# A change to a kernel

A Trainium2 kernel in raw Bass. Each change is traced through the code before it is run; then its result is given, and at the end why.

## The inputs

From the reference program:

~~~python
D_MODEL = 1024
BATCH = 1
SEQ = 512
DEPTH = 2
DEC_BATCH = 8
DEC_SEQ = 1
PAST_LEN = 4096
PAGE_SIZE = 128
N_EVEN = (DEPTH + 1) // 2
N_ODD = DEPTH // 2
CHUNK = 64
CONV_W = 4
EPS = 1e-6
DN_HEADS = 4
DN_DK = 128
DN_DV = 128
DN_QK = DN_HEADS * DN_DK
DN_V = DN_HEADS * DN_DV
DN_CONV_DIM = 2 * DN_QK + DN_V
SSM_HEADS = 8
SSM_P = 64
SSM_INNER = SSM_HEADS * SSM_P
SSM_GROUPS = 2
SSM_N = 128
SSM_CONV_DIM = SSM_INNER + 2 * SSM_GROUPS * SSM_N
MIX_EVEN = DN_V + SSM_INNER
IN_EVEN = DN_CONV_DIM + 2 * DN_HEADS + DN_V + SSM_INNER + SSM_CONV_DIM + SSM_HEADS
GLA_HEADS = 4
GLA_DK = 128
GLA_DV = 256
GLA_K = GLA_HEADS * GLA_DK
GLA_V = GLA_HEADS * GLA_DV
GLA_LR = 16
GLA_NORMALIZER = 16.0
IN_ODD = 2 * GLA_K + 2 * GLA_V + GLA_LR
PEER_HEADS = 8
PEER_DQ = 256
PEER_NKEYS = 128
PEER_TOPK = 16
PEER_N = PEER_NKEYS * PEER_NKEYS
PEER_BLOCK = 256
kernel_name = "hybrid_gdn_ssd_gla_peer_step"
~~~

The reference program's inputs, by name, type and shape:

~~~text
x_prompt: float32 [1, 512, 1024]
x_sample: float32 [8, 1, 1024]
state_dn_conv: float32 [1, 8, 3, 1536]
state_dn: float32 [1, 8, 4, 128, 128]
state_ssm_conv: float32 [1, 8, 3, 1024]
state_ssm: float32 [1, 8, 8, 64, 128]
state_gla: float32 [1, 8, 4, 128, 256]
ln_mix: float32 [2, 1024]
ln_ffn: float32 [2, 1024]
ln_final: float32 [1024]
w_in_even: float32 [1, 1024, 3600]
w_out_even: float32 [1, 1024, 1024]
dn_conv_w: float32 [1, 4, 1536]
dn_a_log: float32 [1, 4]
dn_dt_bias: float32 [1, 4]
dn_norm_w: float32 [1, 128]
ssm_conv_w: float32 [1, 4, 1024]
ssm_conv_b: float32 [1, 1024]
ssm_a_log: float32 [1, 8]
ssm_dt_bias: float32 [1, 8]
ssm_d: float32 [1, 8]
ssm_norm_w: float32 [1, 512]
w_in_odd: float32 [1, 1024, 3088]
gla_w_gate2: float32 [1, 16, 512]
gla_b_gate: float32 [1, 512]
gla_norm_w: float32 [1, 256]
w_out_odd: float32 [1, 1024, 1024]
peer_w_q: float32 [2, 1024, 2048]
peer_keys1: float32 [2, 8, 128, 128]
peer_keys2: float32 [2, 8, 128, 128]
peer_u: float32 [2, 16384, 1024]
peer_v: float32 [2, 16384, 1024]
~~~

## The kernel

This version passes the check below. Parts that the changes do not touch are left out, as marked.

~~~python
import concourse.bass as bass
from concourse import mybir
from contextlib import ExitStack
P = 128
D = 1024
KD = D // P
NP_TOK = 512
NS_TOK = 8
T = 520
EPS = 1e-6
NKEY = 128
TOPK = 16
PH = 8
NEXP = NKEY * NKEY
NPICK = PH * TOPK
RING = 7
SMALL = 8
DIAGS = 4
# ... lines 19 to 29 left out
BASE = {name: sum(b for _, b in GEMMS[:k]) for k, (name, _) in enumerate(GEMMS)}
NBLOCKS = sum(BLOCKS.values())
S = 4
PAIR_AT = (0, 256)
PAIR_N = (256, 264)
MAXN = 264
TILE_AT = (0, 128, 256, 384, 512)
ROWS = (P, P, P, P, NS_TOK)
# ... lines 38 to 60 stand in the diff
END = 1 << 30
# ... lines 62 to 73 stand in the diff
def step_off(u, i):
    return 5 + i // TOPK_AT[u][1]
def done_off(name, j):
    return (KD * j + KD - 1) // RATE[name]
# ... lines 78 to 85 left out
class Strand:
    def __init__(self, work):
        self.work = work
        self.slot = next(work, END)
    def upto(self, now):
        while self.slot <= now:
            self.slot = next(self.work, END)
def build_program(nc, io):
# ... lines 94 to 97 left out
    with ExitStack() as ctx:
# ... lines 99 to 101 left out
        def sem(name):
            if name not in sems:
                sems[name] = ctx.enter_context(nc.semaphore(name))
            return sems[name]
        xT = sb("xT", [P, KD, T])
# ... lines 107 to 121 left out
        ps = ctx.enter_context(nc.psum_tensor("ps", [P, 8, 512], f32))
        ident = masks[:, IDENT, :]
# ... lines 124 to 129 left out
        ring = sb("ring", [P, RING, 2 * D])
        htok = sb("htok", [P, 3, D])
        otok = sb("otok", [P, D])
        diag = sb("diag", [P, DIAGS, P])
        picked = sb("picked", [P, 2, NPICK], u32)
        gates = sb("gates", [P, 2, NPICK])
        ids = sb("ids", [P, 2, NPICK])
# ... lines 137 to 140 left out
        gated = sb("gated", [P, SMALL])
# ... lines 142 to 184 left out
        def scan_temps(sc):
            return [sc.take(12, P), sc.take(12, P)] + [sc.take(4, P) for _ in range(11)] + \
                [sc.take(4, 512), sc.take(2, P), sc.take(12), sc.take(12), sc.take(12), sc.take(4), sc.take(8)]
        temps = (scan_temps(Region(scratch, SCRATCH)),
                 scan_temps(Region(ring[:, :, :].rearrange("p r d -> p (r d)"), RING * 2 * D)))
# ... lines 190 to 215 left out
        (bt, dm, dl, e_q, e_k, e_b, kc, ko, gatt, qt, kt, qb) = [ok.take(4, P) for _ in range(12)]
# ... lines 217 to 221 left out
        states = [s_gla] + [ok.take(4, 256) for _ in range(3)] + [s_gla]
        og = Region(scratch, SCRATCH)
        sm_gla = [og.take(8, 256) for _ in range(2)]
# ... lines 225 to 264 left out
        side_sel = (pack[:, 0:64], pack[:, 64:128])
        own_head = pack[R64, 128:136]
        own_token = pack[R64, 136:144]
# ... lines 268 to 274 stand in the diff
            return FINAL[p][0:2] if k == 4 else (PAIR_AT[p], PAIR_N[p])
        def norm_slot(k, p):
            if k == 4:
                return lambda off: FINAL[p][3] + off if p < 2 else END - 1
            if k < 2:
                base = E_NORM if k == 0 else E_OUT
                return lambda off: even_slot(p, base + off)
            base = O_NORM if k == 2 else O_OUT[p]
            return lambda off: odd_slot(p, base + off)
        def square_off(k, c):
            return c if k % 2 == 0 else done_off(("even_out", "odd_out")[k // 2], c) + 1
        def even_scan(n):
            return lambda off: even_slot(1, E_SCAN + E_SCAN_LEN * (n % 2) + off) if n > 1 else off
# ... lines 288 to 292 left out
        def odd_scan(n):
            return lambda off: odd_slot(n // 2, O_SCAN + O_SCAN_LEN * (n % 2) + off)
        block = ctx.enter_context(nc.Block())
        @block.sync
        def _(sp):
            n = 0
            for dst, src in ((masks[:, :, :], io["masks"]), (xT[:, :, :], io["xT"]), (ln[:, :, :], io["ln"]),
# ... lines 300 to 315 left out
        def _(pool):
            LAG = RING
            def even(p):
                def at(off):
                    return even_slot(p, off + LAG)
                if p:
                    yield at(E_IN + done_off("even_in", 19))
                    pool.wait_ge(sem("chosen"), 2)
# ... lines 324 to 353 left out
                pool.wait_ge(sem("h_ready"), norm_no(1, p) + 1)
# ... lines 355 to 357 left out
            def odd(p):
                def at(off):
                    return odd_slot(p, off + LAG)
# ... lines 361 to 380 left out
                pool.wait_ge(sem("h_ready"), norm_no(3, p) + 1)
                pool.dma_start(keys, io["keys"][1]).then_inc(sem("keys_loaded"), 16)
            def mixers():
# ... lines 384 to 386 left out
                for p in range(3):
                    yield norm_slot(4, p)(20 + LAG)
                    pool.wait_ge(sem("h_ready"), norm_no(4, p) + 1)
                    c0, n = norm_cols(4, p)
                    pool.dma_start(io["o_y"][:, :, c0:c0 + n], y_out[p]).then_inc(sem("y_stored"), 16)
            pool.iota(iota[:, :], pattern=[[1, TOPK]], base=0, channel_multiplier=0,
# ... lines 393 to 407 stand in the diff
                    elif g >= RING:
                        pool.wait_ge(sem("v_done"), TURNED[g - RING + 1])
                    pool.indirect_dma_start(
                        out=ring[:, g % RING, :], out_offset=None, in_=io["uv"][L],
                        in_offset=bass.IndirectOffsetOnAxis(ap=index, axis=0)).then_inc(sem(f"uv_loaded{g % RING}"), 16)
                    front.upto(g)
            front.upto(END - 1)
# ... lines 415 to 421 left out
        def _(pe):
            def mm(out, lhsT, rhs, start=True, stop=True):
                return pe.matmul(out, lhsT, rhs, start=start, stop=stop)
            def norm(k, p):
                n = norm_cols(k, p)[1]
                yield norm_slot(k, p)(square_off(k, KD - 1) + 1)
                pe.wait_ge(sem("squares_added"), (norm_no(k, p) + 1) * KD)
# ... lines 429 to 437 left out
            def head_sums(out, squares, heads, first=True, final=True):
                for i, h in enumerate(heads):
# ... lines 440 to 443 left out
            def head_rows(outs, n):
                for h, out in enumerate(outs):
                    last = mm(out, ident[0:NS_TOK, h:h + 1].to_broadcast([NS_TOK, P]), root_rows[0:NS_TOK, 0:n])
                last.then_inc(sem("rows_ready"), 1)
            def even_gates(p, i):
                if p and i == 0:
                    pe.wait_ge(sem("htok_ready"), 2)
                rows = NS_TOK if i == 2 else P
                for c in range(KD):
                    last = mm(ps[0:rows, 4, 16 * i:16 * i + 16], hT[:, c, i * P:i * P + rows], small_w[:, c, :],
# ... lines 454 to 466 left out
            def gemm(name, p, slot, off, norm):
                n = PAIR_N[p]
                yield slot(p, off)
                pe.wait_ge(sem("h_ready") if norm is not None else sem("mix_ready"),
                           norm_no(norm, p) + 1 if norm is not None else 2 * (name == "odd_out") + p + 1)
                for j in range(BLOCKS[name]):
                    b = FIRST_BLOCK[name, p] + j
                    for c in range(KD):
                        if (KD * j + c) % RATE[name] == 0:
                            yield slot(p, off + (KD * j + c) // RATE[name])
# ... lines 477 to 489 left out
            def scan_even(n):
# ... lines 491 to 512 left out
                for h in range(4):
                    last = mm(ps[:, E, h * P:(h + 1) * P], beta[:, n, h:h + 1].to_broadcast([P, P]), ident)
# ... lines 515 to 682 left out
            def scan_odd(n):
# ... lines 684 to 705 left out
                for h in range(4):
                    last = pe.transpose(ps[:, 6, h * P:(h + 1) * P], kc[:, h, :], ident)
                last.then_inc(sem("gatt_mm"), 1)
                def added(c):
# ... lines 710 to 717 left out
                added(0)
# ... lines 719 to 724 left out
                added(1)
                yield slot(14)
                pe.wait_ge(sem("s_ready"), 4 * n + 2)
                added(2)
                yield slot(16)
                pe.wait_ge(sem("s_ready"), 4 * n + 3)
                added(3)
# ... lines 732 to 740 left out
            def sample_odd():
                def slot(off):
                    return odd_slot(1, O_SAMPLE + off + 2)
# ... lines 744 to 746 left out
                for q in range(4):
                    if q:
                        pe.wait_ge(sem("gla_states_new"), q)
                    for b in range(2):
                        for h in range(4):
                            if h % 2 == 0:
                                yield slot(1 + 9 * q + 2 * b + h // 2)
                            for k in range(2):
                                o = (h * 2 + k) * P
                                last = mm(ps[:, 2 + 2 * b + o // 512, o % 512:o % 512 + P],
                                          oproj[:, 8 + 2 * h + k, 256 + 2 * q + b:256 + 2 * q + b + 1].to_broadcast([P, P]),
                                          ident)
# ... lines 759 to 768 left out
            def odd(p):
# ... lines 770 to 772 left out
                pe.wait_ge(sem("htok_ready"), (4, 6)[p])
# ... lines 774 to 801 left out
            def mixers():
                pe.wait_ge(sem("params"), 16 * NLOADS)
                pe.wait_ge(sem("eps_ready"), 1)
                for layer in (even, odd):
                    for p in range(2):
                        yield from layer(p)
# ... lines 808 to 814 stand in the diff
                    pe.wait_ge(sem("keys_loaded"), 16 * (2 * L + p + 1))
                    name = f"query{L}"
# ... lines 817 to 826 stand in the diff
                        for k in range(2 * PH):
                            if k % 4 == 0:
                                yield topk_slot(u, k // 4)
                            if t == S:
                                last = mm(ps[:, 4, 0:NKEY], zq[:, k, :], keys[:, k, :], k == 0, k == 2 * PH - 1)
                                continue
                            last = mm(ps[0:rows, 4 + k // 4, (k % 4) * P:(k % 4 + 1) * P], query[:, k, at:at + rows], keys[:, k, :])
                        last.then_inc(sem("score_mm"), 1)
                    if t != S:
                        yield topk_slot(u, 5)
                        pe.wait_ge(sem("score_ready"), score_no(u))
                        for c in range(KD):
                            last = pe.transpose(ps[:, 4 + c // 4, (c % 4) * P:(c % 4 + 1) * P], hT[:, c, at:at + P], ident)
                        if t == 2:
                            for c in range(KD):
                                last = pe.transpose(ps[0:NS_TOK, 6 + c // 4, (c % 4) * P:(c % 4 + 1) * P],
                                                    hT[:, c, 256:264], ident)
                        last.then_inc(sem("htok_mm"), 1)
                    if t == S:
                        yield topk_slot(u, 7)
                        pe.wait_ge(sem("halves_ready"), L + 1)
# ... lines 848 to 850 left out
                        yield topk_slot(u, 13)
                        pe.wait_ge(sem("chosen"), u + 1)
                        for side in range(2):
# ... lines 854 to 861 stand in the diff
                last.then_inc(sem("spread"), 1)
# ... lines 863 to 900 stand in the diff
        def _(act):
            def f(out, in_, func, **k):
                return act.activation(out, in_, func, **k)
            def square(k, p, c):
                c0, n = norm_cols(k, p)
                q = norm_no(k, p)
                if k == 4:
                    act.wait_ge(sem("added"), FINAL[p][2])
# ... lines 909 to 915 stand in the diff
            def root(k, p):
                n = norm_cols(k, p)[1]
                act.wait_ge(sem("ssq_ready"), norm_no(k, p) + 1)
                f(nrt[:, 0:n], ps[:, 2, 0:n], ACT.Sqrt, scale=1.0 / D, bias=eps[:, 0:1]).then_inc(sem("root_ready"), 1)
# ... lines 920 to 926 left out
            def copy(name, p, j, dst):
                b = FIRST_BLOCK[name, p] + j
                act.wait_ge(sem("gemm_done"), b + 1)
                f(dst, ps[:, 2 + b % 2, 0:PAIR_N[p]], ACT.Copy).then_inc(sem("gemm_free"), 1)
            def first_scores(h):
                act.wait_ge(sem("score_mm"), score_no(0, h))
                f(score[:, 2 * h:2 * h + 2, :].rearrange("p k i -> p (k i)"),
                  ps[:, 4 + h % 4, 0:2 * P], ACT.Copy).then_inc(sem("score_ready"), 1)
            def query_copies(L, p, slot, off):
                for j in range(2 * PH):
                    yield slot(p, off + done_off(f"query{L}", j) + 1)
                    if p and j == 0:
                        for name, count in ((("even_stored", 64),), (("gla_chunk_stored0", 32), ("gla_chunk_stored1", 32)))[L]:
                            act.wait_ge(sem(name), count)
                    copy(f"query{L}", p, j, query[:, j, 0:PAIR_N[p]])
                    if L == 0 and p == 0 and j >= 4 and j % 2 == 0:
                        first_scores(j // 2 - 2)
                if L == 0 and p == 0:
# ... lines 945 to 959 left out
            def scan_even(n):
# ... lines 961 to 970 left out
                for l in range(1, LEVELS):
                    yield slot(12 + 3 * (l - 1))
                    act.wait_ge(sem(f"vt_mm{q}"), 6 * m + l)
                    f(vt, bank4(A), ACT.Copy).then_inc(sem(f"vt_ready{q}"), 1)
                yield slot(29)
                act.wait_ge(sem(f"end_mm{q}"), 4 * m + 1)
                f(wt, bank4(E), ACT.Copy, scale=-1.0).then_inc(sem(f"end_copied{q}"), 1)
                yield slot(30)
                act.wait_ge(sem(f"end_mm{q}"), 4 * m + 2)
                f(vn, bank4(A), ACT.Copy).then_inc(sem(f"end_copied{q}"), 1)
            def even(p):
                n = PAIR_N[p]
                yield from norm(0, p)
                for j in range(28):
                    yield even_slot(p, E_IN + done_off("even_in", j) + 1)
                    if j < 20:
# ... lines 987 to 991 left out
                        if p:
                            f(ends[:, j, :], ps[:, 2 + b % 2, 253:264], ACT.Copy)
                        else:
                            f(hist[:, j, :], ps[:, 2 + b % 2, 253:256], ACT.Copy)
# ... lines 996 to 1043 left out
            def scan_odd(n):
# ... lines 1045 to 1053 left out
                f(vtok, ps[:, 3:5, :].rearrange("p b (v i) -> p (b v) i", v=4), ACT.Copy).then_inc(sem("vtok_ready"), 1)
            def odd(p):
# ... lines 1056 to 1063 left out
                f(glrT[0:16, 0:n], ps[0:16, 4, 0:n], ACT.Copy).then_inc(sem("glr_ready"), 1)
# ... lines 1065 to 1092 left out
            def mixers():
                act.wait_ge(sem("params"), 16 * NLOADS)
                act.wait_ge(sem("eps_ready"), 1)
                for layer in (even, odd):
                    for p in range(2):
                        yield from layer(p)
# ... lines 1099 to 1105 stand in the diff
                        act.wait_ge(sem("zeroed"), L + 1)
                        f(zq_own, query[:, :, 256:264], ACT.Copy).then_inc(sem("padded"), 1)
                    yield topk_slot(u, 4)
                    if u:
                        act.wait_ge(sem("score_mm"), score_no(u))
                        act.wait_ge(sem("chosen"), u)
                    if t == S:
                        f(s_score, ps[:, 4, 0:NKEY], ACT.Copy).then_inc(sem("score_ready"), 1)
                    elif u:
                        f(score.rearrange("p (b k) i -> p b (k i)", b=4), ps[:, 4:8, :], ACT.Copy).then_inc(sem("score_ready"), 1)
                    if t != S:
# ... lines 1117 to 1127 stand in the diff
                    act.wait_ge(sem("best_diff"), u + 1)
                    v = s_diff[R64] if t == S else diff
                    f(v, v, ACT.Exp).then_inc(sem("best_exp"), 1)
# ... lines 1131 to 1139 stand in the diff
                    act.wait_ge(sem("gelu_done"), g + 1)
                    gate = tail_gate[:, k:k + 1] if t == S else gates[:, HSLOT[t], k:k + 1]
                    f(gated[:, s:s + 1], act_v[:, s:s + 1], ACT.Copy, scale=gate).then_inc(sem("gated"), 1)
                    if not ASIDE[g]:
                        act.wait_ge(sem("gated"), g + 1)
                        d = TURNED[g]
                        if d >= DIAGS:
                            act.wait_ge(sem("v_done"), d - DIAGS + 1)
                        if t == S:
                            dst, src = diag[:, d % DIAGS, 0:NS_TOK], oneh[:, k * NS_TOK:(k + 1) * NS_TOK]
                        else:
                            dst, src = diag[:, d % DIAGS, :], ident
# ... lines 1152 to 1164 stand in the diff
            tt, stt, tsc, cp = dve.tensor_tensor, dve.scalar_tensor_tensor, dve.tensor_scalar, dve.tensor_copy
            SUB, ADD, MUL = ALU.subtract, ALU.add, ALU.mult
            scale = float(P) ** -0.5
            def signal(name):
# ... lines 1169 to 1174 left out
            def add_square(k, p, c):
                n = norm_cols(k, p)[1]
                dve.drain()
                dve.wait_ge(sem("squares_ready"), norm_no(k, p) * KD + c + 1)
                if c == 0:
                    cp(nacc[:, 0:n], nsq[:, 0, 0:n]).then_inc(sem("squares_added"), 1)
                else:
                    tt(nacc[:, 0:n], nacc[:, 0:n], nsq[:, c % 2, 0:n], ADD).then_inc(sem("squares_added"), 1)
            def scale_rows(k, p):
                c0, n = norm_cols(k, p)
                slot = norm_slot(k, p)
                off = square_off(k, KD - 1) + 3
                yield slot(off)
                dve.wait_ge(sem("root_ready"), norm_no(k, p) + 1)
# ... lines 1189 to 1193 left out
                for c in range(KD):
                    if c == 4:
                        yield slot(off + 1)
                    last = stt(out[:, c, 0:n], xT[:, c, c0:c0 + n], ln[:, k, c:c + 1], nrt[:, 0:n], MUL, MUL)
# ... lines 1198 to 1204 left out
            def residual(name, p, k):
                c0, n = PAIR_AT[p], PAIR_N[p]
                slot = norm_slot(k, p)
                for j in range(KD):
# ... lines 1209 to 1211 left out
                    x = xT[:, j, c0:c0 + n]
                    tt(x, ps[:, 2 + b % 2, 0:n], x, ADD).then_inc(sem("gemm_free"), 1)
# ... lines 1214 to 1218 left out
            def conv_block(p, j):
# ... lines 1220 to 1225 left out
                for s in range(1, 4):
                    if s > 1 or p:
                        dve.drain()
                    last = stt(y, x[:, 3 - s:259 - s], conv_w[:, j, 3 - s:4 - s], y, MUL, ADD)
                last.then_inc(sem("conv_done"), 1)
            def conv_sample():
# ... lines 1232 to 1234 left out
                dve.wait_ge(sem("chosen"), 2)
                tt(acc_c, x_new, wcol(3), MUL)
                cp(tail_c.rearrange("p k n -> p n k"), ends[:, :, 0:3])
                for k in range(3):
                    tt(tmp_c, buf_c[:, k], wcol(k), MUL)
                    dve.drain()
                    tt(acc_c, acc_c, tmp_c, ADD)
                    cp(new_c[:, k], x_new if k == 2 else buf_c[:, k + 1])
                    dve.drain()
                tt(conv[:, :, 256:264], acc_c, conv_b[:, :].rearrange("p (n a) -> p n a", a=1).to_broadcast([P, 20, NS_TOK]), ADD)
# ... lines 1245 to 1255 left out
            def gates_even(p):
# ... lines 1257 to 1263 left out
                tt(g_raw[:, r], g_raw[:, r], small_b[:, :].rearrange("p (a c) -> p a c", a=1).to_broadcast([P, count, 16]), ADD)
# ... lines 1265 to 1566 left out
            def sample_odd():
# ... lines 1568 to 1572 left out
                for q in range(4):
# ... lines 1574 to 1582 left out
                    for b in range(2):
                        yield slot(5 + 9 * q + b)
                        dve.wait_ge(sem("gla_rows"), q + 1)
                        for h in range(4):
                            s = sm_gla[q % 2][:, b * 4 + h, :]
                            o = 256 + 2 * q + b
                            stt(s, ps[:, 2 + 2 * b + h // 2, (h % 2) * 256:(h % 2) * 256 + 256], oproj[:, 4 + h, o:o + 1], s, MUL, ADD)
# ... lines 1590 to 1620 left out
            def mixers():
                for c, v in enumerate((EPS, P * EPS, 1.0)):
# ... lines 1623 to 1627 left out
                for c, (low, high) in enumerate(((float(P), 1.0), (P * EPS, EPS), (1.0 / P, 1.0 / 256))):
                    dve.memset(eps[:, 3 + c:4 + c], high)
                dve.drain()
                for c, (low, high) in enumerate(((float(P), 1.0), (P * EPS, EPS), (1.0 / P, 1.0 / 256))):
# ... lines 1632 to 1639 left out
            def kept_sums(R, H):
                rows, heads = R.stop, H.stop - H.start
                v = topv[R, 2 * H.start:2 * H.stop].rearrange("p (h s) a -> p h s a", s=2)
                for a, b, n in KEPT:
                    at = ROW_AT[a]
                    tt(cand[R, H, at:at + (b - a) * n].rearrange("p h (a b) -> p h a b", b=n),
                       v[:, :, 0, a:b].rearrange("p h (a b) -> p h a b", b=1).to_broadcast([rows, heads, b - a, n]),
                       v[:, :, 1:2, 0:n].to_broadcast([rows, heads, b - a, n]), ADD)
            def place(step, R, H):
                rows, heads = R.stop, H.stop - H.start
# ... lines 1650 to 1653 left out
                full, full4 = [rows, heads * TOPK, TOPK], [rows, heads, TOPK, TOPK]
                def each(v):
                    return v[R].rearrange("p (k a) -> p k a", k=1)
                if step == 0:
                    cp(posf[R, H], bestj[R, H])
                    tt(first_of[R, H], of[:, :, 0, :], each(row_at_high).to_broadcast([rows, heads, TOPK]), ADD)
                elif step in (1, 8):
# ... lines 1661 to 1663 left out
                elif step == 2:
                    tt(e4, e4, first_of[R, H].rearrange("p h (k a) -> p h k a", k=1).to_broadcast(full4), MUL)
                elif step == 3:
                    dve.reduce_max(ids[R, 0, cols], e, axis=X)
                elif step == 4:
                    cp(posu[R, H], ids[R, 0, cols].rearrange("p (h k) -> p h k", k=TOPK))
                elif step == 5:
                    tsc(posu[R, H], posu[R, H], 7, None, ALU.logical_shift_right)
                elif step == 6:
                    cp(row_of[R, H], posu[R, H])
                elif step == 7:
                    i0 = ids[R, 0, cols].rearrange("p (h k) -> p h k", k=TOPK)
                    stt(i0, row_of[R, H], -float(NKEY), i0, MUL, ADD)
                    tt(posf[R, H], posf[R, H], row_of[R, H], SUB)
                elif step == 9:
                    tt(e4, e4, of[:, :, 1:2, :].to_broadcast(full4), MUL)
# ... lines 1680 to 1686 stand in the diff
                    dve.wait_ge(sem("score_ready"), score_no(u))
                if i < 80:
                    part, k = divmod(i, 16)
                    src, vals, idx = score[R, k, :], topv[R, k, :], topi[R, k, :]
                elif 82 <= i < 122:
                    part, k = divmod(i - 82, 8)
# ... lines 1693 to 1699 left out
                elif part == 1:
                    dve.max_index(idx[:, 0:8], vals[:, 0:8], src)
                elif part == 2:
                    dve.match_replace(out=src, in_to_replace=vals[:, 0:8], in_values=src, imm_value=-3e38)
                elif part == 3:
                    dve.max(vals[:, 8:16], src)
                elif part == 4:
                    dve.max_index(idx[:, 8:16], vals[:, 8:16], src)
                elif i == 80:
                    cp(topf[R], topi[R])
                elif i == 81:
                    kept_sums(R, slice(0, PH))
                elif i == 122:
                    tt(diff[R], bests[R], bests[R, :, 0:1].to_broadcast([rows, PH, TOPK]), SUB)\
                        .then_inc(sem("best_diff"), 1)
                elif i < 134:
                    place(i - 123, R, slice(0, PH))
                elif i == 134:
                    stt(picked[R, HSLOT[t], :], ids[R, 0, :], float(NKEY), ids[R, 1, :], MUL, ADD)
                elif i == 135:
                    dve.wait_ge(sem("best_exp"), u + 1)
                    dve.reduce_sum(ssum[R], diff[R], axis=X)
                elif i == 136:
# ... lines 1723 to 1729 stand in the diff
                    dve.sem_inc(sem("chosen"), 1)
            def best16(vals, idx, src):
                dve.max(vals[:, 0:8], src)
                dve.drain()
# ... lines 1734 to 1741 left out
            def first_choice(h):
                dve.wait_ge(sem("score_ready"), score_no(0, h + GROUP - 1))
                halves, heads = slice(2 * h, 2 * h + 2 * GROUP), slice(h, h + GROUP)
                for src, vals, idx, span in ((score, topv, topi, halves), (cand, bests, bestj, heads)):
                    rows = range(span.start, span.stop)
                    for k in rows:
                        dve.max(vals[:, k, 0:8], src[:, k, :])
                    dve.drain()
                    for k in rows:
                        dve.max_index(idx[:, k, 0:8], vals[:, k, 0:8], src[:, k, :])
                    dve.drain()
                    for k in rows:
                        dve.match_replace(out=src[:, k, :], in_to_replace=vals[:, k, 0:8], in_values=src[:, k, :], imm_value=-3e38)
                    dve.drain()
                    for k in rows:
                        dve.max(vals[:, k, 8:16], src[:, k, :])
                    dve.drain()
                    for k in rows:
# ... lines 1760 to 1771 left out
                stt(picked[:, 0, cols], ids[:, 0, cols], float(NKEY), ids[:, 1, cols], MUL, ADD).then_inc(sem("first_picked"), 1)
            def sample_choice(u, L):
# ... lines 1774 to 1780 left out
                dve.wait_ge(sem("halves_mm"), L + 1)
                cp(s_side[R64], ps[R64, 6, 0:4 * TOPK].rearrange("p (s f a) -> p s f a", s=2, f=2))
                dve.drain()
                tt(s_cand[R64], s_side[R64, 0, 0, :].rearrange("p (a b) -> p a b", b=1).to_broadcast([64, TOPK, TOPK]),
                   s_side[R64, 1, 0:1, :].to_broadcast([64, TOPK, TOPK]), ADD)
# ... lines 1786 to 1790 left out
                for side, (op, by) in enumerate(((ALU.logical_shift_right, 4), (ALU.bitwise_and, 15))):
# ... lines 1792 to 1802 left out
                stt(s_id[R64, 0, :], s_id[R64, 0, :], float(NKEY), s_id[R64, 1, :], MUL, ADD)
# ... lines 1804 to 1813 left out
                       s_id[R64, side:side + 1, :].to_broadcast([64, PH, TOPK]),
                       own_head.rearrange("p (h a) -> p h a", a=1).to_broadcast([64, PH, TOPK]), MUL)
                signal("chosen")
# ... lines 1817 to 1828 stand in the diff
                        yield from sample_choice(u, L)
                        continue
                    if u == 0:
# ... lines 1832 to 1838 left out
            def add_v(g):
                u = [v for v in range(len(UNITS)) if FIRST[v] <= g][-1]
                weight = gated[:, g % SMALL:g % SMALL + 1]
                dve.wait_ge(sem("gated"), g + 1)
                if SUMMED[g] == SUMMED[FIRST[u]]:
                    if u:
                        dve.wait_ge(sem("out_mm"), u)
                    last = tsc(otok[:, :], ring[:, g % RING, D:2 * D], weight, None, MUL)
                else:
                    dve.wait_ge(sem("side_done"), SUMMED[g])
                    last = stt(otok[:, :], ring[:, g % RING, D:2 * D], weight, otok[:, :], MUL, ADD)
                last.then_inc(sem("side_done"), 1)
            def join_out(u):
                dve.wait_ge(sem("v_done"), TURNED[FIRST[u + 1]])
                dve.wait_ge(sem("side_done"), SUMMED[FIRST[u + 1]])
                x = otok.rearrange("p (b i) -> p b i", b=2)
                tt(x, x, ps[:, 0:2, :], ADD).then_inc(sem("otok_ready"), 1)
# ... lines 1856 to 1880 stand in the diff
                    else:
                        h = htok[:, HSLOT[t], :]
                    dve.wait_ge(sem(f"uv_loaded{g % RING}"), 16 * (g // RING + 1))
                    x = ring[:, g % RING, 0:D]
# ... lines 1885 to 1895 stand in the diff
            add_out(len(UNITS) - 1)
            front.upto(END - 1)
INPUTS = dict(
    masks=(P, NMASK, P), xT=(P, KD, T), ln=(P, 5, KD), conv_w=(P, 20, 4), conv_b=(P, 20), small_w=(P, KD, 16),
# ... lines 1900 to 1902 left out
    keys0=(P, 16, NKEY), keys1=(P, 16, NKEY), weights=(NBLOCKS, P, D),
    uv0=(NEXP, 2 * D), uv1=(NEXP, 2 * D))
# ... lines 1905 to 1907 left out
def constant_masks():
# ... lines 1909 to 1911 left out
    for l in range(LEVELS):
        s = 1 << l
        m.append((r // (2 * s) == c // (2 * s)) & (r // s < c // s))
    m.append((r // GC == c // GC) & (c >= r))
# ... lines 1916 to 1925 left out
def kernel(**inp):
# ... lines 1927 to 1931 left out
    def rows(w):
        return w.reshape(KD, P, -1).transpose(1, 0, 2)
    def blocks(w):
        return w.reshape(KD, P, -1, P).transpose(2, 1, 0, 3).reshape(-1, P, D)
# ... lines 1936 to 1945 left out
    ins = dict(
        masks=constant_masks(),
        pack=packing(),
        xT=x.T.reshape(KD, P, T).transpose(1, 0, 2),
# ... lines 1950 to 1953 left out
        small_w=rows(np.concatenate([a_in, dt_in, b_in], axis=1)),
        glr_w=rows(glr),
# ... lines 1956 to 1983 left out
    y = r["out_o_y"].transpose(2, 1, 0).reshape(T, D)
# ... lines 1985 to 1992 left out
~~~

## The check

Each version is built for the chip and then run in the instruction-level simulator with its race detector on. The run must end, and the outputs must be finite and agree with the reference within bounds. A version can fail by a data race, a semaphore race, a deadlock, NaN or inf, wrong values, a read of memory that it has not written, or a refusal by the build. The simulator fills memory that was never written with NaN and refuses most reads of bytes that still belong to an earlier tile.

## Change 1, to the kernel above

~~~diff
--- before.py
+++ after.py
@@ -38,23 +38,38 @@
 ORDER = [(name, p) for names in (("even_in", "even_out", "query0"), ("odd_in", "odd_out", "query1"))
          for p in range(2) for name in names]
 FIRST_BLOCK = {k: sum(BLOCKS[n] for n, _ in ORDER[:i]) for i, k in enumerate(ORDER)}
-UNITS = [(0, t) for t in (0, 1, 2, 3, S)] + [(1, t) for t in (0, 1, 2, S, 3)]
-SAMPLE = (4, 8)
+UNITS = [(L, t) for L in range(2) for t in range(4)]
+CHOICES = [(L, t) for L in range(2) for t in (0, 1, 2, 3, S)]
+SAMPLE = (4, 9)
+SAMPLE_FROM, SAMPLE_STEP = 72, 7
+def picks(t):
+    order = []
+    for k in range(NPICK):
+        i, rest = divmod(k - SAMPLE_FROM, SAMPLE_STEP)
+        if t == 3 and rest == 0 and 0 <= i < NS_TOK:
+            order.append((S, i))
+        order.append((t, k))
+    return order
+PICKS = [picks(t) for _, t in UNITS]
+COUNT = [len(order) for order in PICKS]
+FIRST = [sum(COUNT[:u]) for u in range(len(UNITS) + 1)]
+SAMPLE_G = [[FIRST[4 * L + 3] + PICKS[3].index((S, i)) for i in range(NS_TOK)] for L in range(2)]
 KEPT = ((0, 1, 16), (1, 4, 8), (4, 8, 4), (8, 16, 1))
 ROW_AT = [0, 16, 24, 32, 40, 44, 48, 52] + list(range(56, 64))
 NCAND = 64
 COUNT = [NS_TOK if t == S else NPICK for _, t in UNITS]
 FIRST = [sum(COUNT[:u]) for u in range(len(UNITS) + 1)]
-SHARE = {0: "00211111", 1: "11123100", 2: "01221112", 3: "22100000", 5: "01221111", 6: "11222100"}
+SHARE = {0: "11211111", 1: "11123100", 2: "01221112", 3: "22100000", 4: "01221111", 5: "11222100"}
 WHICH = ((), (2,), (1, 3), (1, 2, 3), (0, 1, 2, 3))
-ASIDE = [u in SHARE and 0 < k < COUNT[u] - 1 and k % 4 in WHICH[int(SHARE[u][k // 16])]
-         for u in range(len(UNITS)) for k in range(COUNT[u])]
+ASIDE = [t != S and u in SHARE and 0 < k < NPICK - 1 and k % 4 in WHICH[int(SHARE[u][k // 16])]
+         for u in range(len(UNITS)) for t, k in PICKS[u]]
 SUMMED = [sum(ASIDE[:g]) for g in range(len(ASIDE) + 1)]
 TURNED = [g - n for g, n in enumerate(SUMMED)]
 HAS_ASIDE = [any(ASIDE[FIRST[u]:FIRST[u + 1]]) for u in range(len(UNITS))]
 HSLOT = (0, 1, 0, 1, 2)
-HTOK = [4 * L + (1, 2, 3, 4, 3)[t] for L, t in UNITS]
-BEFORE = {u: [v for v in range(u) if HSLOT[UNITS[v][1]] == HSLOT[UNITS[u][1]]][-1:] for u in range(len(UNITS))}
+HTOK = [4 * L + (1, 2, 3, 4, 3)[t] for L, t in CHOICES]
+ENDS = [SAMPLE_G[L][-1] + 1 if t == S else FIRST[4 * L + t + 1] for L, t in CHOICES]
+BEFORE = [[ENDS[v] for v in range(w) if HSLOT[CHOICES[v][1]] == HSLOT[CHOICES[w][1]]][-1:] for w in range(len(CHOICES))]
 GROUP = 2
 def score_no(u, h=PH - 1):
     return h + 1 if u == 0 else PH + u
@@ -62,12 +77,13 @@
 EVEN_B, ODD_A, ODD_B = 0, 260, 521
 RATE = {"even_in": 6, "even_out": 6, "query0": 6, "odd_in": 4, "odd_out": 4, "query1": 4}
 LEAD = 2
+SPREAD_LEAD = 3
 TOPK_AT = [(-1, 1, -1), (0, 4, 127), (211, 5, 255), (256, 5, 383), (290, 6, 511),
-           (438, 2, 519), (521, 5, 647), (739, 6, 775), (777, 6, 903), (793, 3, 911)]
+           (438, 2, 519), (521, 5, 647), (739, 6, 775), (777, 4, 903), (820, 6, 960)]
 def even_slot(p, off):
     return min(EVEN_B + off, FIRST[2] - 1) if p else -1
 def odd_slot(p, off):
-    return min(ODD_B + off, FIRST[7] - 1) if p else min(ODD_A + off, FIRST[5] - 1)
+    return min(ODD_B + off, FIRST[6] - 1) if p else min(ODD_A + off, FIRST[4] - 1)
 def topk_slot(u, off):
     at, _, limit = TOPK_AT[u]
     return -1 if u == 0 else min(at + off, limit)
@@ -268,7 +284,7 @@
         row_at, row_at_high = pack[:, 144:160], pack[:, 160:176]
         fin = Region(keep, KEEP)
         y_out = [fin.take(KD, n) for n in (256, 128, 136)]
-        FINAL = ((0, 256, 7, 784), (256, 128, 8, 908), (384, 136, 10, END - 1))
+        FINAL = ((0, 256, 6, 784), (256, 128, 7, 908), (384, 136, 8, END - 1))
         def norm_no(k, p):
             return 8 + p if k == 4 else 4 * (k // 2) + 2 * p + k % 2
         def norm_cols(k, p):
@@ -393,15 +409,15 @@
                       allow_small_or_imprecise_dtypes=True).then_inc(sem("iota_ready"), 1)
             front = Strand(mixers())
             front.upto(-1)
-            for u, (L, t) in enumerate(UNITS):
-                if t == S:
-                    pool.wait_ge(sem("tail_chosen"), L + 1)
-                elif u:
-                    pool.wait_ge(sem("chosen"), u + 1)
-                for k in range(COUNT[u]):
-                    g = FIRST[u] + k
+            for u, (L, unit) in enumerate(UNITS):
+                if u:
+                    pool.wait_ge(sem("chosen"), 5 * L + unit + 1)
+                for j, (t, k) in enumerate(PICKS[u]):
+                    g = FIRST[u] + j
                     if u == 0 and k % (GROUP * TOPK) == 0:
                         pool.wait_ge(sem("first_picked"), k // (GROUP * TOPK) + 1)
+                    if t == S:
+                        pool.wait_ge(sem("tail_chosen"), L + 1)
                     index = tail_pick[:, k:k + 1] if t == S else picked[:, HSLOT[t], k:k + 1]
                     if g >= RING and ASIDE[g - RING]:
                         pool.wait_ge(sem("side_done"), SUMMED[g - RING + 1])
@@ -808,7 +824,7 @@
                 for p in range(3):
                     yield from norm(4, p)
             def choice():
-                for u, (L, t) in enumerate(UNITS):
+                for u, (L, t) in enumerate(CHOICES):
                     rows, p = ROWS[t], t >= 2
                     at = TILE_AT[t] - PAIR_AT[p]
                     yield topk_slot(u, 0)
@@ -817,10 +833,10 @@
                     pe.wait_ge(sem("gemm_free"), FIRST_BLOCK[name, int(p)] + BLOCKS[name])
                     if u:
                         pe.wait_ge(sem("htok_ready"), max(HTOK[0:u]))
-                    if u and UNITS[u - 1][1] == S:
-                        pe.wait_ge(sem("tail_chosen"), UNITS[u - 1][0] + 1)
+                    if u and CHOICES[u - 1][1] == S:
+                        pe.wait_ge(sem("tail_chosen"), CHOICES[u - 1][0] + 1)
                     if t == 1 and L:
-                        pe.wait_ge(sem("dotted"), FIRST[u - 1])
+                        pe.wait_ge(sem("dotted"), SAMPLE_G[0][-1] + 1)
                     if t == S:
                         pe.wait_ge(sem("padded"), L + 1)
                     if u:
@@ -854,8 +870,12 @@
                             last = mm(ps[:, 7, side * NS_TOK:(side + 1) * NS_TOK], ids[R64, side, :], own_token)
                         last.then_inc(sem("tail_mm"), 1)
             def spread(L, b):
+                if b == 0:
+                    pe.wait_ge(sem("tail_chosen"), L + 1)
+                    pe.wait_ge(sem("htok_ready"), HTOK[5] if L == 0 else HTOK[9])
+                    pe.wait_ge(sem("root_ready"), norm_no(3, 0) + 1 if L == 0 else norm_no(4, 1) + 1)
                 if b >= 2:
-                    pe.wait_ge(sem("dotted"), FIRST[SAMPLE[L]] + b - 1)
+                    pe.wait_ge(sem("dotted"), SAMPLE_G[L][b - 2] + 1)
                 for h in range(2):
                     last = mm(ps[:, 4 + 2 * (b % 2) + h, :], ident[0:NS_TOK, b:b + 1].to_broadcast([NS_TOK, P]),
                               htok[0:NS_TOK, 2, 512 * h:512 * h + 512])
@@ -863,38 +883,36 @@
             front, choose = Strand(mixers()), Strand(choice())
             front.upto(-1)
             choose.upto(-1)
-            for u, (L, t) in enumerate(UNITS):
-                if t == S:
-                    pe.wait_ge(sem("tail_chosen"), L + 1)
-                    pe.wait_ge(sem("htok_ready"), max(HTOK[0:u + 2]))
-                    spread(L, 0)
-                    spread(L, 1)
+            for u, (L, unit) in enumerate(UNITS):
                 front.upto(FIRST[u] + LEAD - 1)
                 choose.upto(FIRST[u] + LEAD - 1)
                 if u:
                     pe.wait_ge(sem("added"), u)
-                for k in range(COUNT[u]):
-                    g = FIRST[u] + k
-                    if t == S and k + 2 < NS_TOK:
-                        spread(L, k + 2)
+                for j, (t, k) in enumerate(PICKS[u]):
+                    g = FIRST[u] + j
+                    if g + SPREAD_LEAD in SAMPLE_G[L]:
+                        spread(L, SAMPLE_G[L].index(g + SPREAD_LEAD))
                     if not ASIDE[g]:
                         pe.wait_ge(sem("weighed"), TURNED[g + 1])
                         d = TURNED[g] % DIAGS
                         for h in range(2):
                             if t == S:
-                                out, weight = ps[0:NS_TOK, h, :], diag[:, d, 0:NS_TOK]
+                                out, weight, n = ps[0:NS_TOK, 2 + h, :], diag[:, d, 0:NS_TOK], NS_TOK
                             else:
-                                out, weight = ps[:, h, :], diag[:, d, :]
-                            last = mm(out, weight, ring[:, g % RING, D + 512 * h:D + 512 * h + 512], k == 0, k == COUNT[u] - 1)
+                                out, weight, n = ps[:, h, :], diag[:, d, :], NPICK
+                            last = mm(out, weight, ring[:, g % RING, D + 512 * h:D + 512 * h + 512], k == 0, k == n - 1)
                         last.then_inc(sem("v_done"), 1)
-                    if k < COUNT[u] - 1:
+                    if j < COUNT[u] - 1:
                         front.upto(min(g + LEAD, FIRST[u + 1] - 1))
                         choose.upto(min(g + LEAD, FIRST[u + 1] - 1))
                 pe.wait_ge(sem("otok_ready"), u + 1)
-                rows = ROWS[t]
                 for c in range(KD):
-                    out = ps[:, 0, c * rows:(c + 1) * rows] if t == S else ps[:, c // 4, (c % 4) * P:(c % 4 + 1) * P]
-                    last = pe.transpose(out, otok[0:rows, c * P:(c + 1) * P], ident[0:rows, 0:rows])
+                    last = pe.transpose(ps[:, c // 4, (c % 4) * P:(c % 4 + 1) * P], otok[:, c * P:(c + 1) * P], ident)
+                if unit == 3:
+                    pe.wait_ge(sem("sample_out"), L + 1)
+                    for c in range(KD):
+                        last = pe.transpose(ps[:, 2, c * NS_TOK:(c + 1) * NS_TOK], htok[0:NS_TOK, 2, c * P:(c + 1) * P],
+                                            ident[0:NS_TOK, 0:NS_TOK])
                 last.then_inc(sem("out_mm"), 1)
             front.upto(END - 1)
         @block.scalar
@@ -909,7 +927,7 @@
                 elif k % 2:
                     act.wait_ge(sem("gemm_free"), FIRST_BLOCK[("even_out", "odd_out")[k // 2], p] + c + 1)
                 elif k:
-                    act.wait_ge(sem("added"), (2, 5)[p])
+                    act.wait_ge(sem("added"), (2, 4)[p])
                 if q * KD + c > 1:
                     act.wait_ge(sem("squares_added"), q * KD + c - 1)
                 f(nsq[:, c % 2, 0:n], xT[:, c, c0:c0 + n], ACT.Square).then_inc(sem("squares_ready"), 1)
@@ -1099,7 +1117,7 @@
                 for p in range(3):
                     yield from norm(4, p)
             def choice():
-                for u, (L, t) in enumerate(UNITS):
+                for u, (L, t) in enumerate(CHOICES):
                     rows = ROWS[t]
                     if t == S:
                         yield topk_slot(u, 0)
@@ -1117,11 +1135,11 @@
                         yield topk_slot(u, 6)
                         act.wait_ge(sem("htok_mm"), HTOK[u])
                         for v in BEFORE[u]:
-                            act.wait_ge(sem("dotted"), FIRST[v + 1])
+                            act.wait_ge(sem("dotted"), v)
                         last = f(htok[:, HSLOT[t], :].rearrange("p (b i) -> p b i", b=2), ps[:, 4:6, :], ACT.Copy)
                         if t == 2:
                             for v in BEFORE[SAMPLE[L]]:
-                                act.wait_ge(sem("dotted"), FIRST[v + 1])
+                                act.wait_ge(sem("dotted"), v)
                             last = f(htok[0:NS_TOK, HSLOT[S], :].rearrange("p (b i) -> p b i", b=2), ps[0:NS_TOK, 6:8, :], ACT.Copy)
                         last.then_inc(sem("htok_ready"), 1)
                     yield topk_slot(u, 10 if t == S else step_off(u, 122))
@@ -1131,9 +1149,9 @@
             front, choose = Strand(mixers()), Strand(choice())
             front.upto(-1)
             choose.upto(-1)
-            for u, (L, t) in enumerate(UNITS):
-                for k in range(COUNT[u]):
-                    g = FIRST[u] + k
+            for u, (L, unit) in enumerate(UNITS):
+                for j, (t, k) in enumerate(PICKS[u]):
+                    g = FIRST[u] + j
                     s = g % SMALL
                     act.wait_ge(sem("dotted"), g + 1)
                     f(act_v[:, s:s + 1], pre[:, s:s + 1], ACT.Gelu_apprx_tanh).then_inc(sem("gelu_done"), 1)
@@ -1152,13 +1170,15 @@
                         f(dst, src, ACT.Copy, scale=gated[:, s:s + 1]).then_inc(sem("weighed"), 1)
                     front.upto(g)
                     choose.upto(g)
+                    if g == SAMPLE_G[L][-1] + 3:
+                        act.wait_ge(sem("v_done"), TURNED[SAMPLE_G[L][-1] + 1])
+                        f(htok[0:NS_TOK, 2, :].rearrange("p (b i) -> p b i", b=2), ps[0:NS_TOK, 2:4, :], ACT.Copy)\
+                            .then_inc(sem("sample_out"), 1)
                 if HAS_ASIDE[u]:
                     continue
                 act.wait_ge(sem("v_done"), TURNED[FIRST[u + 1]])
-                if u:
-                    act.wait_ge(sem("out_mm"), u)
-                rows = ROWS[t]
-                f(otok[0:rows].rearrange("p (b i) -> p b i", b=2), ps[0:rows, 0:2, :], ACT.Copy).then_inc(sem("otok_ready"), 1)
+                act.wait_ge(sem("out_mm"), u)
+                f(otok.rearrange("p (b i) -> p b i", b=2), ps[:, 0:2, :], ACT.Copy).then_inc(sem("otok_ready"), 1)
             front.upto(END - 1)
         @block.vector
         def _(dve):
@@ -1680,7 +1700,7 @@
                 elif step == 10:
                     dve.reduce_sum(ids[R, 1, cols], e, axis=X)
             def topk_step(u, i):
-                L, t = UNITS[u]
+                L, t = CHOICES[u]
                 rows = ROWS[t]
                 R = slice(0, rows)
                 if i == 0:
@@ -1723,7 +1743,7 @@
                     dve.reciprocal(ssum[R], ssum[R])
                 elif i == 137:
                     for v in BEFORE[u]:
-                        dve.wait_ge(sem("gated"), FIRST[v + 1])
+                        dve.wait_ge(sem("gated"), v)
                     tt(gates[R, HSLOT[t], :].rearrange("p (h k) -> p h k", h=PH), diff[R],
                        ssum[R].rearrange("p (h a) -> p h a", a=1).to_broadcast([rows, PH, TOPK]), MUL)
                 elif i == 138:
@@ -1817,12 +1837,12 @@
                 yield topk_slot(u, 14)
                 dve.wait_ge(sem("tail_mm"), L + 1)
                 for v in BEFORE[u]:
-                    dve.wait_ge(sem("gated"), FIRST[v + 1])
+                    dve.wait_ge(sem("gated"), v)
                 cp(tail_pick[:, :], ps[:, 7, 0:NS_TOK])
                 cp(tail_gate[:, :], ps[:, 7, NS_TOK:2 * NS_TOK])
                 signal("tail_chosen")
             def choice():
-                for u, (L, t) in enumerate(UNITS):
+                for u, (L, t) in enumerate(CHOICES):
                     if u == 0:
                         dve.wait_ge(sem("iota_ready"), 1)
                     if t == S:
@@ -1856,25 +1876,19 @@
             def add_out(u):
                 dve.wait_ge(sem("out_mm"), u + 1)
                 t = UNITS[u][1]
-                x = xT[:, :, TILE_AT[t]:TILE_AT[t] + ROWS[t]]
-                if t == S:
-                    y = ps[:, 0, 0:KD * NS_TOK].rearrange("p (c b) -> p c b", c=KD)
-                else:
-                    y = ps[:, 0:2, :].rearrange("p b (c i) -> p (b c) i", c=4)
-                tt(x, x, y, ADD).then_inc(sem("added"), 1)
+                x = xT[:, :, TILE_AT[t]:TILE_AT[t] + P]
+                last = tt(x, x, ps[:, 0:2, :].rearrange("p b (c i) -> p (b c) i", c=4), ADD)
+                if t == 3:
+                    x = xT[:, :, TILE_AT[S]:TILE_AT[S] + NS_TOK]
+                    last = tt(x, x, ps[:, 2, 0:KD * NS_TOK].rearrange("p (c b) -> p c b", c=KD), ADD)
+                last.then_inc(sem("added"), 1)
             front, choose = Strand(mixers()), Strand(choice())
             front.upto(-1)
             choose.upto(-1)
-            for u, (L, t) in enumerate(UNITS):
-                if t != S:
-                    dve.wait_ge(sem("htok_ready"), HTOK[u])
-                if t == S:
-                    if ASIDE[FIRST[u] - 2]:
-                        add_v(FIRST[u] - 2)
-                    if HAS_ASIDE[u - 1]:
-                        join_out(u - 1)
-                for k in range(COUNT[u]):
-                    g = FIRST[u] + k
+            for u, (L, unit) in enumerate(UNITS):
+                dve.wait_ge(sem("htok_ready"), HTOK[5 * L + unit])
+                for j, (t, k) in enumerate(PICKS[u]):
+                    g = FIRST[u] + j
                     if t == S:
                         dve.wait_ge(sem("spread"), L * NS_TOK + k + 1)
                         h = ps[:, 4 + 2 * (k % 2):6 + 2 * (k % 2), :]
@@ -1885,11 +1899,11 @@
                     if t == S:
                         x = x.rearrange("p (b i) -> p b i", b=2)
                     stt(x, x, 1.0, h, MUL, MUL, accum_out=pre[:, g % SMALL:g % SMALL + 1]).then_inc(sem("dotted"), 1)
-                    if g >= 2 and ASIDE[g - 2] and not (t == S and k == 0):
+                    if g >= 2 and ASIDE[g - 2]:
                         add_v(g - 2)
-                    if k == 0 and u and t != S and HAS_ASIDE[u - 1]:
+                    if j == 0 and u and HAS_ASIDE[u - 1]:
                         join_out(u - 1)
-                    if k == 1 and u:
+                    if j == 1 and u:
                         add_out(u - 1)
                     front.upto(g)
                     choose.upto(g)
~~~

### Trace

1. The diff, hunk by hunk.
 - Constants: UNITS becomes 8 token tiles; CHOICES keeps ten entries; PICKS, SAMPLE_G, ENDS and a first definition of COUNT and FIRST are new; SHARE, ASIDE, HTOK and BEFORE are re-keyed.
 - TOPK_AT, the `odd_slot` limits and FINAL get new numbers.
 - Pool: one loop over PICKS, with `tail_chosen` awaited inside it; touches `ring` and `uv_loaded{g % RING}`.
 - PE choice loop and `spread`: CHOICES, `dotted`, banks 4 to 7.
 - PE main loop: sample sums go to banks 2 and 3; a new wait on `sample_out`; sample transposes go to bank 2.
 - ACT: `added` thresholds, BEFORE values, the copy of banks 2:4 to `htok` slot 2, `sample_out`.
 - DVE: `topk_step`, `sample_choice`, `add_out` with a second add, and the main loop on `j`.

2. Constants, as they run top to bottom. `PICKS = [picks(t) for _, t in UNITS]`: for t = 0, 1, 2 there are 128 entries; for t = 3, eight (S, i) are inserted at k = 72 + 7i, so 136. The first `COUNT = [len(order) for order in PICKS]` is 128,128,128,136,128,128,128,136, and the first FIRST is 0,128,256,384,520,648,776,904,1040.
 SAMPLE_G uses that FIRST. The index of (S, i) in PICKS[3] is 72 + 8i, so SAMPLE_G[0] = 456, 464, ..., 512 and SAMPLE_G[1] = 976, 984, ..., 1032.

3. Do those tables survive? Below KEPT and NCAND two context lines remain: `COUNT = [NS_TOK if t == S else NPICK for _, t in UNITS]` and `FIRST = [sum(COUNT[:u]) for u in range(len(UNITS) + 1)]`. UNITS has no S now, so COUNT is 128 eight times and FIRST becomes 0,128,256,384,512,640,768,896,1024. SAMPLE_G keeps the older base. ASIDE is built from PICKS and has 1040 entries, so SUMMED and TURNED count the 136-long units. TOPK_AT limits 519, 647, 775 and 903 also fit the older FIRST (520 - 1 and so on).

4. Loops with real numbers. Every engine uses `for j, (t, k) in enumerate(PICKS[u])` with `g = FIRST[u] + j`. Unit 3 runs g = 384 .. 519. Unit 4 starts at `FIRST[4]` = 512. So g = 512 .. 519 occur twice on Pool, PE, ACT and DVE. Unit 7 runs 896 .. 1031.
 Could this fail while the program is built? The highest index used is TURNED[1032], within 1041 entries, so Python raises nothing.

5. Does the ring stand the repeat? Slot of 512 is 512 % 7 = 1, and 519 % 7 = 1 as well.
 In unit 3 Pool loads g = 519 into slot 1 after the wait for g - RING = 512: `v_done` at TURNED[513], or `side_done`. Entry 512 of `ASIDE` is the sample pick (S, 7), which `t != S` keeps from being aside, so the `v_done` branch is taken.
 Next on the Pool queue comes unit 4, j = 0: `pool.wait_ge(sem("chosen"), 5 * L + unit + 1)` with L = 1, unit 0, value 6. Choice 5 has TOPK_AT (438, 2, 519), and its step 138 falls at 438 + 5 + 69 = 512, so DVE signals `chosen` around its first g = 512, before it has dotted 519.
 Then g = 512 again: `ASIDE[505]` is false, so the wait is `v_done` at TURNED[506]. That value was passed long ago, as the 519 load itself needed TURNED[513].

6. So the second load of g = 512 writes `ring[:, 1, :]` with no wait on anything that used row 519. Nothing orders it after the first DMA's landing, after the DVE `stt(x, x, ...)` on slot 1 at g = 519, or after the PE matmul that reads its second half. The Trainium skill's DMA page states that two DMAs through the same engine are not ordered in their writes, and that the completion semaphore is the ordering available. Pool waits on no `uv_loaded`. These are unordered accesses to SBUF bytes.
 The following repeats do the same: 513 goes to slot 2, last filled by the first g = 513, with only TURNED[507] as its guard.

7. Semaphores along the way. DVE at unit 3, g = 519 waits `uv_loaded1` for 16 * (74 + 1) = 1200. Slot 1 receives its 75th load from 519 and its 76th from the second 512, both possibly in flight, so sixteen increments may come from a mix. That is also a semaphore hazard from the same cause.
 DVE at unit 4, g = 512 waits only 16 * 74 = 1184, already met, so its dot may read the slot before the new row lands.

8. PSUM at the same boundary. `join_out(3)` waits `v_done` for TURNED[FIRST[4]] = TURNED[512], but unit 3 goes on accumulating into `ps[:, h, :]` until g = 519, which is TURNED[520]. DVE runs it after its unit 4 dot, whose own wait was already met. The eight last matmuls into banks 0 and 1 may therefore still run while DVE reads those banks. The Trainium skill on PSUM calls that a bank collision.

9. ACT in unit 4: `act.wait_ge(sem("dotted"), g + 1)` with g = 512 asks for 513, while `dotted` has reached at least 520 from unit 3. ACT can read `pre` before DVE writes it. All later waits keyed on g run eight counts early.

10. The end of layer 1. ACT signals when `g == SAMPLE_G[L][-1] + 3`. For L = 0 that is 515, reached in unit 3, so `sample_out` gets 1. For L = 1 it is 1035, while unit 7 ends at 1031. PE's `pe.wait_ge(sem("sample_out"), L + 1)` with 2 is never met. The run would hang there if it got so far, which is half a run after step 5.

11. Remaining places, briefly. Sample sums in banks 2 and 3 share with GEMM blocks (`2 + b % 2`); norm traffic there also uses bank 2. The odd `front` work starts at 521 for p = 1, after the 515 copy, and `spread(L, 0)` waits on `root_ready`. That arrangement looks separated in layer 0. The last sample row's `tail_gate` use waits on BEFORE, with ENDS 513 for w = 4. No earlier fault than unit 4 appears in the printed lines.

12. Weighing. The stale COUNT and FIRST give certain failure. First met is the boundary of units 3 and 4: ring slot 1 rewritten with no order, and banks 0 and 1 read while matmuls write. The `uv_loaded1` mix accompanies it, and the hang on `sample_out` lies at the end of layer 1. With the race detector on, the expected first report is a data race.

Verdict before the run: it fails with a data race (chance of passing: 2 in 100).

### Result

The version failed with a data race.

~~~text
RaceCondition: Single-core race (core 0)
WRITE(ring) without proper synchronization with prior op WRITE(ring) that updates uv_loaded1 to 1200, but this WRITE only waited on uv_loaded1 >= 1184. Both are SDMA packets (numbered per (queue, engine) ring, over the whole run, in the order their producers registered them): prior is packets on SWDGE queue 0 (qPoolDynamic) engines 0,1,2,3,4,5,6,7,8,9,10,11,12,13,14,15 (#531 on engine 0); current is packets on SWDGE queue 0 (qPoolDynamic) engines 0,1,2,3,4,5,6,7,8,9,10,11,12,13,14,15 (#532 on engine 0): same ring (engine 0), but no packet from #531 up to (not including) #532 carries DMB or WB, [cut]
Prior Instruction I-2636 :  PL DMACopy out=[dt.float32@ring_set+2048:[[14336, 128], [1, 2048]]] in=[dt.float32@in_uv0_set:[[2048, 16384], [1, 2048]], dt.uint32@picked_set+255:[[256, 128], [1, 1]], R[Pool_last_index_2634]] queue=qPoolDynamic mode=Copy oob_is_err=True cce_op=AluOpType.bypass single_packet=False ant_dge_precooked=False  update:S[uv_loaded1]+=16
Current Instruction I-2641 :  PL DMACopy out=[dt.float32@ring_set+2048:[[14336, 128], [1, 2048]]] in=[dt.float32@in_uv1_set:[[2048, 16384], [1, 2048]], dt.uint32@picked_set:[[256, 128], [1, 1]], R[Pool_last_index_2639]] queue=qPoolDynamic mode=Copy oob_is_err=True cce_op=AluOpType.bypass single_packet=False ant_dge_precooked=False  update:S[uv_loaded1]+=16
~~~

## Trying a fix

Steps 3 and 6 found this: the stale `COUNT` and `FIRST` make g = 512 repeat after 519. Prior I-2636 is the load for 519, raising `uv_loaded1` to 1200; current I-2641, from `in_uv1_set`, is the repeat and knows only 1184. Deleting both stale lines restores one base for every engine.

~~~diff
--- before.py
+++ after.py
@@ -58,6 +58,4 @@
 ROW_AT = [0, 16, 24, 32, 40, 44, 48, 52] + list(range(56, 64))
 NCAND = 64
-COUNT = [NS_TOK if t == S else NPICK for _, t in UNITS]
-FIRST = [sum(COUNT[:u]) for u in range(len(UNITS) + 1)]
 SHARE = {0: "11211111", 1: "11123100", 2: "01221112", 3: "22100000", 4: "01221111", 5: "11222100"}
 WHICH = ((), (2,), (1, 3), (1, 2, 3), (0, 1, 2, 3))
~~~

`FIRST` stays 0, 128, 256, 384, 520, 648, 776, 904, 1040, so no g repeats, `join_out(3)` waits for `TURNED[520]`, and unit 7 reaches 1035 for `sample_out`. The slot limits 519, 647, 775 and 903 fit this base. The remaining risk is the sharing of banks 2 to 7 between samples, norms and GEMM blocks in layer 1, which the first failure hid; its printed waits look sufficient, so a pass is likelier than not. Chance of passing: 81 in 100.

The patched version passed the check.

The run confirms that deleting the two stale lines is enough for the check; the patched version was not run on a chip. The patch cures the fault: each g occurs once, so every ring load again waits for its slot's last use. It adds no wait and gives up no part of the change. The bank sharing that the forecast named as a risk raised no fault in this run.

## Why change 1 failed

The Trainium skill's DMA page gives the rule: one engine and queue do not order the writes of two DMAs; a wait on the first one's completion does. Before the change UNITS held S, so `FIRST` matched the loops, and the `v_done` or `side_done` wait at g - RING covered the slot's last use. A chip would be harmed too: the writes are unordered and row 519 may still be in use.

The trace in hindsight. The trace's forecast was right. Steps 3, 5 and 6 decided it, with the stale guard `TURNED[506]` for the second g = 512, and step 7's counts hold.

Step 8 is false in "The eight last matmuls into banks 0 and 1": g = 512 is the last sample pick and goes to banks 2 and 3, so seven picks, 513 to 519, make fourteen matmuls there. Step 11 is false in "`tail_gate` use waits on BEFORE": `BEFORE[4]` is empty, and the 513 stands in `BEFORE[9]`, where layer 1's rewrite of `tail_gate` waits for the last use. Step 9 is too broad in "All later waits keyed on g run eight counts early": `ASIDE` is false for 512 to 519, so the repeats add nothing to `side_done`, and they add one load to each ring slot's `uv_loaded` count, two to slot 1's. The waits on `dotted`, `gelu_done`, `gated` and `v_done` do run eight early.

The early `join_out`, the early `dotted` wait of step 9 and the missing second `sample_out` of step 10 are not what the message reports. The patched version has none of the three, because its `FIRST` matches the 136-pick units.

To carry over. When a change redefines a table such as `COUNT` or `FIRST`, look further down for an older definition of the same name, and check that each unit's start plus its number of loop trips equals the next unit's start.
